# A change to a kernel

A Trainium2 kernel in raw Bass. Each change is traced through the code before it is run; then its result is given, and at the end why.

## The inputs

From the reference program:

~~~python
D_MODEL = 1024
BATCH = 1
SEQ = 256
DEPTH = 2
HEAD_DIM = 64
N_SB = 6
N_DSA = 6
N_IDX = 8
IDX_DIM = 64
TOPK_MAX = 256
N_HG = 4
HG_DK = 128
HG_DV = 64
D_FF = 4 * D_MODEL
ROPE_THETA = 500000.0
ROT_DIM = HEAD_DIM // 4
Q_BLOCK = 128
HG_CHUNK = 64
EPS = 1e-6
F_MIN = 1e-12
NEG = -1e30
W_SB = N_SB * HEAD_DIM
W_DSA = N_DSA * HEAD_DIM
W_HF = N_HG * HG_DK
W_HV = N_HG * HG_DV
IDX_SCALE = (IDX_DIM * N_IDX) ** -0.5
SPLITS = (W_SB, W_SB, W_SB,
          W_DSA, HEAD_DIM, HEAD_DIM,
          N_IDX * IDX_DIM, IDX_DIM, N_IDX,
          W_HF, W_HF, W_HV, W_HV,
          D_MODEL, D_MODEL, D_MODEL)
D_IN = sum(SPLITS)
N_MIXERS = 2
N_HY_LAYERS = (DEPTH + 1) // 2
N_AT_LAYERS = DEPTH // 2
D_MIX = D_MODEL
MEM_LEN = 256
MEM_HEADS = 4
D_MEM = MEM_HEADS * HEAD_DIM
D_MAIN = D_MIX - D_MEM
N_Q_HEADS = D_MAIN // HEAD_DIM
N_KV_HEADS = 4
GQA_GROUP = N_Q_HEADS // N_KV_HEADS
GRID_W = 64
ROPE_THETA_2 = 10000.0
ROPE_AXIS_DIM = HEAD_DIM // 2
HY_ORDER = 2
HY_SHORT = 3
def setup_inputs(seed=0):
    out = dict(first_inputs(seed))
    for name, value in second_inputs(seed + 1).items():
        if name != "x":
            out[name + "_2"] = value
    return out
def setup_inputs(seed=0):
    import zlib
    import numpy as np
    out = dict(_drawn_inputs(seed))
    spreads = {}
    factors = {'qn_dsa': 8.0,
     'kn_dsa': 8.0,
     'hgrn_lb': 3.936,
     'hgrn_onorm': 5.246,
     'ffn_norm_g_2': 3.47,
     'mem_norm_g_2': 8.0,
     'final_norm_g_2': 2.868,
     'hy_filt_b1_2': 5.543,
     'hy_filt_b2_2': 7.032,
     'hy_filt_freq_2': 8.0,
     'at_q_norm_g_2': 8.0,
     'at_k_norm_g_2': 8.0}
    for name, (base, spread) in spreads.items():
        noise = np.random.default_rng([zlib.crc32(name.encode()), seed]).standard_normal(out[name].shape)
        drawn = base * np.exp(spread * noise) if base else spread * noise
        out[name] = __import__('jax').numpy.asarray(drawn.astype(out[name].dtype))
    for name, factor in factors.items():
        out[name] = (out[name] * factor).astype(out[name].dtype)
    return out
~~~

## The kernel

This version passes the check below. Parts that the changes do not touch are left out, as marked.

~~~python
import math
from contextlib import ExitStack, contextmanager
import numpy as np
import concourse.bass as bass
from concourse import mybir
F32 = mybir.dt.float32
I32 = mybir.dt.int32
ALU = mybir.AluOpType
ACT = mybir.ActivationFunctionType
AX = mybir.AxisListType.X
P = 128
T = 256
NT = T // P
D = 1024
ND = D // P
DEPTH = 2
HD = 64
EPS = 1e-6
NEG = -1e30
N_SB = N_DSA = 6
N_IDX = 8
K_TOP = min(256, T // 4)
N_HG = 4
HG_DK = 128
D_FF = 4 * D
ROT = HD // 4
F_MIN = 1e-12
IDX_SCALE = (HD * N_IDX) ** -0.5
C_SQ, C_SK, C_SV = 0, 384, 768
C_DSA = 1152
W_DSA = 384 + 64 + 64 + 512 + 64 + 8
C_HQ = C_DSA + W_DSA
C_HI = C_HQ + 1024
C_GATE = C_HI + 512
D_IN = C_GATE + 3 * D
NBLK = 17
HG_LEVELS = (128, 64, 32, 16, 8, 4, 2, 1)
MASKED = (16, 8, 4, 2, 1, 0)
D_MAIN = 768
NM = D_MAIN // P
N_QH, N_KV, N_MEM = 12, 4, 4
N_EXP = 16
CAP = 2 * T // N_EXP
E_FF = 768
N_FEAT = 33
FILT = 64
ORD = 2
NC2 = ORD * D_MAIN
SLOTS = 6
SLOT = 3072
TINY = -3.0e38
class Signal:
    def __init__(self, prog, name, start=0):
        self.prog, self.name, self.count = prog, name, start
        self.sem = prog.nc.alloc_semaphore(name)
        prog.signals.append(self)
    def mark(self):
        return Mark(self, self.count, self.prog.loop)
class Mark:
    def __init__(self, signal, count, loop):
        self.signal, self.count, self.loop = signal, count, loop
    def value(self):
        loop = self.loop
        if loop is None:
            return self.count
        per = loop.per.get(self.signal.name, 0)
        if loop.closed:
            return self.count + (loop.n - 1) * per
        return loop.reg * per + self.count if per else self.count
class Loop:
    def __init__(self, name, n, per):
        self.name, self.n, self.per, self.closed, self.reg = name, n, per, False, None
class Engine:
    def __init__(self, prog, eng, name):
        self.prog, self.eng, self.name = prog, eng, name
        self.sig = Signal(prog, "s_" + name)
        self.seen = {}
    def __call__(self, *marks):
        for m in marks:
            if m is None:
                continue
# ... lines 82 to 90 left out
    def done(self, inst, signal=None):
        s = signal or self.sig
        inst.then_inc(s.sem, 1)
        s.count += 1
        return s.mark()
    @property
    def last(self):
        return self.sig.mark()
class Program:
    def __init__(self, nc, per_iteration):
# ... lines 101 to 111 left out
        self.ring = nc.alloc_sbuf_tensor("ring", [P, SLOTS, SLOT], F32)
        self.units = self.units_used = 0
        self.psum = nc.alloc_psum_tensor("psum", [P, 4, 2, 512], F32)
        self.free_marks = [[] for _ in range(4)]
        self.free_order = [0, 1, 2, 3]
    def meet(self):
        marks = [e.sig.mark() for e in self.engines] + [self.used.mark()]
        for e in self.engines:
            e(*[m for m in marks if m.count])
        self.free_marks = [[] for _ in range(4)]
    @contextmanager
    def loop_of(self, name, n):
        loop = Loop(name, n, self.per_iteration.get(name, {}))
        start = {s.name: s.count for s in self.signals}
        with self.nc.Fori(0, n) as i:
            loop.reg = i
            self.loop = loop
            self.meet()
            yield i
        self.loop = None
        gave = {s.name: s.count - start.get(s.name, 0) for s in self.signals}
        gave = {k: v for k, v in gave.items() if v}
        if name in self.per_iteration:
            assert gave == self.per_iteration[name]
        self.per_iteration[name] = gave
        loop.per, loop.closed = gave, True
        for s in self.signals:
            s.count += (n - 1) * gave.get(s.name, 0)
        self.units_used += (n - 1) * gave.get("used", 0)
    def dma(self, engine, name, pairs, *after):
        s = Signal(self, f"in_{name}")
        engine(*after)
        for to, of in pairs:
            engine.eng.dma_start(to, of).then_inc(s.sem, 16)
            s.count += 16
        return s.mark()
    def unit(self, src, rows, cols):
        slot = self.units % SLOTS
        need = Mark(self.used, self.units_used + 1, self.loop)
        self.sp(need)
        s = self.landed[slot]
        view = self.ring[:, slot, 0:rows * cols].rearrange("p (c n) -> p c n", c=rows)
        self.nc.sync.dma_start(view, src.rearrange("(c p) n -> p c n", p=P)).then_inc(s.sem, 16)
        s.count += 16
        self.units += 1
        self.units_used += 1
        return view, s.mark()
    def take(self):
        i = self.free_order.pop(0)
        self.pe(*self.free_marks[i])
        return i, self.psum[:, i, :, :]
    def give(self, i, *marks):
        self.free_marks[i] = list(marks)
        self.free_order.append(i)
class Kernel:
    def __init__(self, nc, per_iteration, ins, consts, out, probe=None):
        self.nc, self.ins, self.c, self.out = nc, ins, consts, out
        self.prog = Program(nc, per_iteration)
        p = self.prog
        self.PE, self.A, self.V, self.G = p.pe, p.act, p.dve, p.pool
        self.probes = probe
        self.room, self.names = ExitStack(), {}
    def probe(self, name, ap, *after):
        if self.probes is not None:
            o = self.nc.dram_tensor("dbg_" + name, tuple(ap.shape), F32, kind="ExternalOutput").ap()
            self.probes.append("dbg_" + name)
            m = self.prog.dma(self.G, "dbg_" + name, [(o, ap)], *after)
            self.G(m)
    def sb(self, name, shape, dt=F32):
        self.names[name] = self.names.get(name, 0) + 1
        name += f"_{self.names[name]}" if self.names[name] > 1 else ""
        return self.room.enter_context(self.nc.sbuf_tensor(name, shape, dt))
    def flat(self, t):
        return t[:, :, :].rearrange("p a b -> p (a b)")
    @contextmanager
    def scope(self):
        outer = self.room
        with ExitStack() as self.room:
            yield
            self.prog.meet()
        self.room = outer
    def rstd(self, ss, n, out, after):
        V, A = self.V, self.A
        V(after)
        m = V.done(V.eng.tensor_scalar(out, ss, 1.0 / n, EPS, ALU.mult, ALU.add))
        A(m)
        m = A.done(A.eng.activation(out, out, ACT.Sqrt))
        V(m)
        return V.done(V.eng.reciprocal(out, out))
    def normed_rows(self, x, xn, *after):
        V, A = self.V, self.A
        A(*after)
        V(*after)
        for tt in range(NT):
# ... lines 206 to 213 left out
    def turned(self, xn, xT, gain, *after):
        PE, A, V, p = self.PE, self.A, self.V, self.prog
        PE(*after, self.m_ident)
        marks = []
        for c in range(0, ND, 4):
            i, ps = p.take()
# ... lines 220 to 226 left out
            for k in range(4):
                o, s = xT[:, c + k, :], ps[:, k // 2, (k % 2) * T:(k % 2) * T + T]
                g = gain[:, c + k:c + k + 1]
                if k // 2:
                    a = A.done(A.eng.activation(o, s, ACT.Copy, scale=g))
                else:
                    v = V.done(V.eng.tensor_scalar(o, s, g, None, ALU.mult))
            p.give(i, a, v)
            marks = [a, v]
        return marks
    def unit(self, src, rows, cols):
        u, m = self.prog.unit(src, rows, cols)
        self.PE(m)
        return u
    def project_T(self, src, xT, cols, evacuate):
        PE, p = self.PE, self.prog
        u = self.unit(src, ND, cols)
        n = cols // P
        i, ps = p.take()
# ... lines 246 to 252 left out
        p.give(i, *evacuate(n, flat, m))
    def project(self, src, xT, cols, evacuate):
        PE, p = self.PE, self.prog
        u = self.unit(src, ND, cols)
        i, ps = p.take()
        for tt in range(NT):
            for d in range(ND):
                last = PE.eng.matmul(ps[:, tt, 0:cols], xT[:, d, tt * P:(tt + 1) * P], u[:, d, :],
                                     start=d == 0, stop=d == ND - 1)
        m = PE.done(last, p.used)
        p.give(i, *evacuate(ps[:, :, 0:cols], m))
    def copy_to(self, dst, engine=None, scale=None):
        at = [0]
        def evacuate(n, ps, m):
            o = dst[:, at[0]:at[0] + n, :]
            at[0] += n
            return [self.copy(o, ps, m, engine, scale)]
        return evacuate
    def copy(self, o, i, m, engine=None, scale=None):
        engine = engine or self.A
        engine(m)
        if engine is self.A:
            r = engine.done(engine.eng.activation(o, i, ACT.Copy, scale=1.0 if scale is None else scale))
        elif scale is None:
            r = engine.done(engine.eng.tensor_copy(o, i))
        else:
            r = engine.done(engine.eng.tensor_scalar(o, i, scale, None, ALU.mult))
        self.m_copy = r
        return r
    def accumulate(self, srcs, lhsT, x, after):
        PE, V, p = self.PE, self.V, self.prog
# ... lines 284 to 287 left out
        k, nk = 0, sum(r for _, r in srcs)
        for src, rows in srcs:
            u = self.unit(src, rows, D)
            for r in range(rows):
                for tt in range(NT):
# ... lines 293 to 298 left out
        V(m)
        marks = []
        for tt in range(NT):
            marks.append(V.done(V.eng.tensor_tensor(x[:, tt, :], x[:, tt, :],
                                                    pair[tt].rearrange("p a b -> p (a b)"), ALU.add)))
        p.give(i, marks[0])
        p.give(j, marks[1])
        return marks
    def row_panels(self, w, n):
        out, at = [], 0
        while at < n:
            r = min(3, n - at)
            out.append((w[at * P:(at + r) * P, :], r))
            at += r
        return out
    def setup(self):
        p, c, ins, sb = self.prog, self.c, self.ins, self.sb
        PE, A, V, G = self.PE, self.A, self.V, self.G
# ... lines 317 to 326 left out
        for name in ("norm_mix", "norm_mlp", "hgrn_lb", "mix_norm_g_2", "ffn_norm_g_2", "mem_norm_g_2"):
            a = ins[name]
            n = math.prod(a.shape) // P
            flat = a.rearrange("a (b p) -> (a b) p", p=P) if len(a.shape) == 2 else a.rearrange("(b p) -> b p", p=P)
            rows.append((at, n, flat))
            self.col[name] = at
# ... lines 333 to 351 left out
    def gains(self, name, l=0):
        at = self.col[name] + l * ND
        return self.par[:, 0, at:at + ND]
    def block1_memory(self):
        sb, p, c, A, G = self.sb, self.prog, self.c, self.A, self.G
# ... lines 357 to 364 left out
        self.rot = self.dT[:, 0:4, 0:NBLK * 8]
        self.score = sb("score", [P, NT, T])
        self.work = sb("work", [P, NT, T])
        self.top8 = sb("top8", [P, NT, 8])
        self.small = sb("small", [P, 64])
        self.big1 = self.xn[:, :, :].rearrange("p a (b t) -> p (a b) t", t=T)[:, 0:6, :]
        self.big2 = sb("big2", [P, 6, T])
        self.hqT = sb("hqT", [P, N_HG, T])
        self.hkT = sb("hkT", [P, N_HG, T])
        self.hbT = sb("hbT", [P, N_HG, T])
        self.hw = self.gate[:, 3 * ND:3 * ND + N_HG, :]
        self.hw2 = self.gate[:, 3 * ND + N_HG:4 * ND, :]
        self.hvg = sb("hvg", [P, NT, 512])
        self.att = sb("att", [P, N_HG, 384])
        self.ones = sb("ones", [P, T])
        self.negu = sb("negu", [P, P])
        self.negone = sb("negone", [P, P])
        self.strict = sb("strict", [P, P])
        self.lvl = sb("lvl", [P, len(MASKED), 32])
        self.rc = sb("rc", [P, NT, NBLK * 8])
        self.rsn = sb("rsn", [P, NT, NBLK * 8])
        self.m_c1 = p.dma(G, "consts1", [
            (self.negu[:, :], c["negu"]), (self.strict[:, :], c["strict"]),
            (self.lvl[:, :, :], c["levels"]), (self.rc[:, :, :], c["dsa_cos"]),
            (self.rsn[:, :, :], c["dsa_sin"])])
        V = self.V
        V.done(V.eng.memset(self.negone[:, :], -1.0))
        V.done(V.eng.memset(self.ones[:, :], 1.0))
        self.m_set1 = V.done(V.eng.memset(self.att[:, :, :], 0.0))
        self.gcur = sb("gcur", [P, 2 * ND])
        self.lb = sb("lb", [P, DEPTH, N_HG])
        self.lbc = sb("lbc", [P, 2, N_HG])
        self.qkg = sb("qkg", [P, 2, HD])
        self.og = sb("og", [P, 1])
        at = self.col["hgrn_lb"]
        a = [self.par[:, 0, at + l * N_HG:at + (l + 1) * N_HG] for l in range(DEPTH)]
        s = self.small
        V(self.m_par)
        V.done(V.eng.tensor_tensor(s[:, 0:4], a[0], a[1], ALU.max))
        V(V.last)
        V.done(V.eng.tensor_tensor(s[:, 4:8], a[0], s[:, 0:4], ALU.subtract))
        m = V.done(V.eng.tensor_tensor(s[:, 8:12], a[1], s[:, 0:4], ALU.subtract))
        A(m)
        m = A.done(A.eng.activation(s[:, 4:12], s[:, 4:12], ACT.Exp))
        V(m)
        V.done(V.eng.tensor_tensor(s[:, 12:16], s[:, 4:8], s[:, 8:12], ALU.add))
        V(V.last)
        V.done(V.eng.reciprocal(s[:, 12:16], s[:, 12:16]))
        V(V.last)
        V.done(V.eng.tensor_tensor(s[:, 4:8], s[:, 4:8], s[:, 12:16], ALU.mult))
        V.done(V.eng.tensor_tensor(s[:, 8:12], s[:, 8:12], s[:, 12:16], ALU.mult))
        V(V.last)
        V.done(V.eng.tensor_tensor(s[:, 16:20], s[:, 4:8], s[:, 8:12], ALU.add))
        V.done(V.eng.tensor_tensor(self.lb[:, 0, :], s[:, 4:8], s[:, 4:8], ALU.subtract))
        V(V.last)
        V.done(V.eng.tensor_tensor(self.lb[:, 1, :], s[:, 16:20], s[:, 4:8], ALU.subtract))
    def layer_vectors(self, l):
        p, V, G, ins = self.prog, self.V, self.G, self.ins
        par, ds = self.par, bass.ds
        qk = [(self.qkg[:, k, :], ins[n][ds(l, 1), :].broadcast_to((P, HD)))
              for k, n in enumerate(("qn_dsa", "kn_dsa"))]
        og = [(self.og[h * HD:(h + 1) * HD, :], ins["hgrn_onorm"][ds(l, 1), :].rearrange("a d -> d a"))
              for h in range(2)]
        self.m_lv = p.dma(G, "layer_vectors", qk + og)
        V.done(V.eng.tensor_copy(self.gcur[:, 0:ND], par[:, 0, ds(self.col["norm_mix"] + l * ND, ND)]))
        V.done(V.eng.tensor_copy(self.gcur[:, ND:], par[:, 0, ds(self.col["norm_mlp"] + l * ND, ND)]))
        V.done(V.eng.tensor_copy(self.lbc[:, 0, :], self.lb[:, ds(l, 1), :].rearrange("p a b -> p (a b)")))
        V(V.last)
        self.m_cur = V.done(V.eng.tensor_scalar(self.lbc[:, 1, :], self.lbc[:, 0, :], -1.0, 1.0, ALU.mult, ALU.add))
    def sb_scores(self, c):
        PE, A, V, p = self.PE, self.A, self.V, self.prog
        PE(self.m_sqk)
        i, ps = p.take()
        for h in range(2):
            r = slice(h * HD, (h + 1) * HD)
            PE.eng.matmul(ps[:, h, 0:T], self.skT[r, c, 0:P], self.sqT[r, c, :], start=True,
                          stop=False, skip_group_check=True)
            last = PE.eng.matmul(ps[:, h, T:T + P], self.skT[r, c, P:T], self.sqT[r, c, P:T],
                                 start=False, stop=False, skip_group_check=True)
        m = PE.done(last)
        z = ps[:, :, 0:384]
        e = self.big1[:, 3 * (c % 2):3 * (c % 2) + 3, :].rearrange("p a b -> p (a b)").rearrange("p (h n) -> p h n", h=2)
        A(m, self.sb_free[c % 2])
        for f, src, kw in ((ACT.Abs, z, {}), (ACT.Exp, e, {"scale": -1.0}), (ACT.Ln, e, {"bias": 1.0})):
            m = A.done(A.eng.activation(e, src, f, **kw))
            A(m)
        V(m, self.m_c1)
        V.done(V.eng.scalar_tensor_tensor(out=e, in0=z, scalar=0.0, in1=e, op0=ALU.max, op1=ALU.add))
        V(V.last)
        for h in range(2):
            d = e[:, h, :].rearrange("p (a b) -> p a b", a=3)[:, 0:3:2, :]
            m = V.done(V.eng.tensor_tensor(d, d, self.strict[:, :].unsqueeze(1).broadcast_to((P, 2, P)),
                                           ALU.mult))
        self.sb_state[c] = (i, ps, e, m)
    def sb_weights(self, c):
        PE, A, G = self.PE, self.A, self.G
        i, ps, e, m = self.sb_state[c]
        PE(m, self.m_set1)
        for h in range(2):
            PE.eng.matmul(ps[:, h, 0:384], self.negu[:, :], e[:, h, :], start=False, stop=False,
                          skip_group_check=True)
            last = PE.eng.matmul(ps[:, h, P:T], self.negone[:, :], e[:, h, T:384], start=False,
                                 stop=True, skip_group_check=True)
        m = PE.done(last)
        A(m)
        m = A.done(A.eng.activation(e, ps[:, :, 0:384], ACT.Exp))
        self.prog.give(i, m)
        G(m)
        for h in range(2):
            d = e[:, h, :].rearrange("p (a b) -> p a b", a=3)[:, 0:3:2, :]
            m = G.done(G.eng.affine_select(out=d, in_=d, compare_op=ALU.is_gt, fill=0.0, base=0,
                                           pattern=[[0, 2], [1, P]], channel_multiplier=-1))
        self.sb_state[c] = (e, m)
    def sb_values(self, c, sb_oT):
        PE, p = self.PE, self.prog
        e, m = self.sb_state[c]
        PE(m, self.m_sv)
        i, ps = p.take()
        for h in range(2):
            o, f = slice(h * HD, (h + 1) * HD), slice((2 * c + h) * HD, (2 * c + h + 1) * HD)
            PE.eng.matmul(ps[o, h, 0:T], self.sv[:, 0, f], e[:, h, 0:T], start=True, stop=False,
                          skip_group_check=True)
            last = PE.eng.matmul(ps[o, h, P:T], self.sv[:, 1, f], e[:, h, T:384], start=False,
                                 stop=True, skip_group_check=True)
        m = PE.done(last)
        self.sb_free[c % 2] = m
        for h in range(2):
            o = slice(h * HD, (h + 1) * HD)
            m = self.copy(sb_oT[o, c, :], ps[o, h, 0:T], m, self.V)
        p.give(i, m)
        return m
    def branch(self, k, w, nrow, oT, after):
        PE, V, G, p = self.PE, self.V, self.G, self.prog
        PE(*after)
        u = self.unit(w, nrow, D)
        for f in range(0, ND, 4):
            i, ps = p.take()
            for q in range(4):
                for r in range(nrow):
                    last = PE.eng.matmul(ps[:, q // 2, (q % 2) * T:(q % 2) * T + T],
                                         u[:, r, (f + q) * P:(f + q + 1) * P], oT[:, r, :],
                                         start=r == 0, stop=r == nrow - 1)
            m = PE.done(last, p.used if f + 4 == ND else None)
            V(m, self.m_gate)
            y = ps.rearrange("p a (b t) -> p (a b) t", t=T)
            g = self.gate[:, k * ND + f:k * ND + f + 4, :]
            if k == 0:
                m = V.done(V.eng.tensor_tensor(self.mixT[:, f:f + 4, :], y, g, ALU.mult))
            else:
                m = V.done(V.eng.tensor_tensor(g, y, g, ALU.mult))
                G(m, self.m_mix.get(f))
                m2 = self.m_mix[f] = G.done(G.eng.tensor_tensor(self.mixT[:, f:f + 4, :], self.mixT[:, f:f + 4, :], g, ALU.add))
            p.give(i, m)
        return m if k == 0 else m2
    def dsa_rows(self):
        V, G = self.V, self.G
# ... lines 521 to 526 left out
        V(V.last)
        m = V.done(V.eng.tensor_reduce(self.small[:, 0:14], sq.rearrange("p (x e) -> p x e", e=HD), AX, ALU.add))
        m = self.rstd(self.small[:, 0:14], HD, self.small[:, 16:30], m)
        V(m)
        r = self.small[:, 16:30].rearrange("p (a h) -> p a h", a=2)
        for tt in range(NT):
            V.done(V.eng.tensor_tensor(qk[:, tt], qk[:, tt], r[:, tt].unsqueeze(2).broadcast_to((P, 7, HD)), ALU.mult))
        V(V.last)
        for tt in range(NT):
# ... lines 536 to 542 left out
        for tt in range(NT):
# ... lines 544 to 551 left out
            V.done(V.eng.tensor_tensor(x1, t[0], t[1], ALU.subtract))
            m = V.done(V.eng.tensor_tensor(x2, t[2], t[3], ALU.add))
            V(m)
        dup = sq[:, 0:512].rearrange("p (a k h e) -> p a k h e", a=2, k=2, h=2)
        for tt in range(NT):
# ... lines 557 to 560 left out
    def dsa_turn(self):
        PE, p, d = self.PE, self.prog, self.dsa
        PE(self.m_rows)
        dup = self.dup
        def src(j, tt):
            if j < 3:
                return d[:, tt, j * P:(j + 1) * P]
            if j in (3, 8):
                return dup[:, tt, 0 if j == 3 else 1].rearrange("p h e -> p (h e)")
            return d[:, tt, 512 + (j - 4) * P:512 + (j - 3) * P]
        order = [4, 5, 6, 7, 8, 0, 1, 2, 3]
        for g in range(0, 9, 4):
            js = order[g:g + 4]
            i, ps = p.take()
            for q, j in enumerate(js):
                for tt in range(NT):
                    last = PE.eng.transpose(ps[:, q // 2, (q % 2) * T + tt * P:(q % 2) * T + tt * P + P],
                                            src(j, tt), self.ident[:, :])
            m = PE.done(last)
            flat = ps.rearrange("p a (b t) -> p (a b) t", t=T)
# ... lines 581 to 589 left out
        self.m_dT = done[-1]
    def dsa_index(self, tt):
        PE, A, V, G, p = self.PE, self.A, self.V, self.G, self.prog
        n = (tt + 1) * P
        PE(self.m_dT)
        sc = self.score[:, tt, 0:n]
        hs = 4 if tt else 8
        first = True
        for h0 in range(0, N_IDX, hs):
            i, ps = p.take()
            for j in range(h0, h0 + hs):
                r = slice((j % 2) * HD, (j % 2 + 1) * HD)
                k = (j - h0) // 2
                last = PE.eng.matmul(ps[:, j % 2, k * n:(k + 1) * n],
                                     self.dT[r, 4 + j // 2, tt * P:(tt + 1) * P], self.dT[r, 8, 0:n],
                                     start=True, stop=True)
            m = PE.done(last)
            rel = self.big1[:, 0:4, :].rearrange("p a b -> p (a b)")
            A(m, self.m_rel)
            m = A.done(A.eng.activation(rel, ps.rearrange("p a b -> p (a b)"), ACT.Relu))
            p.give(i, m)
            V(m)
            for j in range(h0, h0 + hs):
                k = (j % 2) * (hs // 2) + (j - h0) // 2
                w = self.dsa[:, tt, 1088 + j:1089 + j]
                if first:
                    m = V.done(V.eng.tensor_scalar(sc, rel[:, k * n:(k + 1) * n], w, None, ALU.mult))
                else:
                    V(m)
                    m = V.done(V.eng.scalar_tensor_tensor(out=sc, in0=rel[:, k * n:(k + 1) * n], scalar=w, in1=sc,
                                                          op0=ALU.mult, op1=ALU.add))
                first = False
            self.m_rel = m
        G(m)
        self.m_sc[tt] = G.done(G.eng.affine_select(out=sc, in_=sc, compare_op=ALU.is_ge, fill=NEG, base=tt * P,
                                                   pattern=[[-1, n]], channel_multiplier=1))
    def dsa_select(self):
        V = self.V
        V(*self.m_sc)
        for r in range(K_TOP // 8):
            for tt in range(NT):
                n = (tt + 1) * P
                src = self.score if r == 0 else self.work
                V(self.m_mr[tt])
                self.m_mr[tt] = V.done(V.eng.max(out=self.top8[:, tt, :], in_=src[:, tt, 0:n]))
            for tt in range(NT):
                n = (tt + 1) * P
                src = self.score if r == 0 else self.work
                V(self.m_mr[tt])
                self.m_mr[tt] = V.done(V.eng.match_replace(
                    out=self.work[:, tt, 0:n], in_to_replace=self.top8[:, tt, :],
                    in_values=src[:, tt, 0:n], imm_value=TINY))
        for tt in range(NT):
            n = (tt + 1) * P
            w, s = self.work[:, tt, 0:n], self.score[:, tt, 0:n]
            V(self.m_mr[tt])
            V.done(V.eng.tensor_scalar(w, w, 2 * NEG, None, ALU.is_lt))
            V(V.last)
            V.done(V.eng.scalar_tensor_tensor(out=w, in0=s, scalar=0.5 * NEG, in1=w, op0=ALU.is_gt, op1=ALU.mult))
            V(V.last)
            m = V.done(V.eng.tensor_scalar(w, w, -NEG, NEG, ALU.mult, ALU.add))
        self.m_bias = m
    def dsa_attend(self, tt):
        PE, A, V, p = self.PE, self.A, self.V, self.prog
        n = (tt + 1) * P
        bias = self.work[:, tt, 0:n]
        lg = self.big1[:, :, 0:n] if tt else self.big1[:, 0:3, :].rearrange("p a (b n) -> p (a b) n", n=P)
        slots = [0, 2, 1, 3, 4, 5] if tt else [0, 2, 4, 1, 3, 5]
        PE(self.m_dT)
        V(self.m_bias, self.m_lg)
        for group in ([[0, 2, 1, 3], [4, 5]] if tt else [[0, 2, 4, 1, 3, 5]]):
            i, ps = p.take()
            k = len(group) // 2
            for q, h in enumerate(group):
                r = slice((h % 2) * HD, (h % 2 + 1) * HD)
                last = PE.eng.matmul(ps[:, h % 2, (q % k) * n:(q % k + 1) * n],
                                     self.dT[r, h // 2, tt * P:(tt + 1) * P], self.dT[r, 3, 0:n], start=True, stop=True)
            m = PE.done(last)
            V(m)
            for b in range(2):
                s0 = slots.index(group[b * k])
                m = V.done(V.eng.scalar_tensor_tensor(
                    out=lg[:, s0:s0 + k, :], in0=ps[:, b, 0:k * n].rearrange("p (a n) -> p a n", n=n),
                    scalar=HD ** -0.5, in1=bias.unsqueeze(1).broadcast_to((P, k, n)), op0=ALU.mult, op1=ALU.add))
            p.give(i, m)
        V(V.last)
        s = self.small
        V.done(V.eng.tensor_reduce(s[:, 32:38], lg, AX, ALU.max))
        V(V.last)
        m = V.done(V.eng.tensor_scalar(s[:, 32:38], s[:, 32:38], -1.0, None, ALU.mult))
# ... lines 680 to 711 left out
    def ptv(self, kt):
        return self.big2[:, 3 * kt:3 * kt + 3, :].rearrange("p a b -> p (a b)").rearrange("p (h n) -> p h n", h=2)
    def hg_gates(self):
        A, V = self.A, self.V
        q, k, b = self.hqT, self.hkT, self.hbT
        V(self.m_hf)
        for h in range(N_HG):
            m = V.done(V.eng.tensor_scalar(b[:, h, :], k[:, h, :], self.lbc[:, 1, h:h + 1], self.lbc[:, 0, h:h + 1],
                                           ALU.mult, ALU.add))
        V(m)
        V.done(V.eng.tensor_scalar(k[:, :, :], b[:, :, :], -1.0, 1.0, ALU.mult, ALU.add))
        m = V.done(V.eng.tensor_scalar(self.hw[:, :, :], b[:, :, :], F_MIN, None, ALU.max))
        A(m)
        m = A.done(A.eng.activation(self.hw[:, :, :], self.hw[:, :, :], ACT.Ln))
        V(m, self.m_set1)
        for h in range(N_HG):
            m = V.done(V.eng.tensor_tensor_scan(b[:, h, :], self.ones[:, :], self.hw[:, h, :], 0.0, ALU.mult, ALU.add))
        self.m_b = m
    def hg_level(self, m_, w, free):
        A, V = self.A, self.V
        def halves(t):
            v = t[:, :, :].rearrange("p h t -> p (h t)").rearrange("p (n a m) -> p n a m", a=2, m=m_)
            return v[:, :, 0, :], v[:, :, 1, :]
# ... lines 735 to 746 left out
    def hg_big(self):
        PE, V, p = self.PE, self.V, self.prog
        for m_ in HG_LEVELS[:3]:
# ... lines 750 to 754 left out
            for s0 in range(0, T, 2 * m_):
                st, r = s0 // P, s0 % P
                t0 = s0 + m_
                col = t0 if st == 0 else T + t0 - P
                for h in range(N_HG):
                    last = PE.eng.matmul(ps[r:r + m_, st, h * P:h * P + m_], w[:, h, s0:s0 + m_], w[:, h, t0:t0 + m_],
# ... lines 761 to 769 left out
    def hg_small(self):
        PE, V, p = self.PE, self.V, self.prog
        part = self.gatebuf
        for g in range(0, len(MASKED), 3):
            i, ps = p.take()
            j = None
            for q, m_ in enumerate(MASKED[g:g + 3]):
                if m_:
# ... lines 778 to 781 left out
                    lw = rw = w
                else:
                    lw, rw = self.hkT, self.hqT
                    PE(self.m_b, self.m_hq)
                if q == 2:
                    j, ps2 = p.take()
                bank = ps[:, q, :] if q < 2 else ps2[:, 0, :]
                for h in range(N_HG):
                    for blk in range(T // 32):
# ... lines 791 to 806 left out
        for lv in range(1, len(MASKED)):
            V.done(V.eng.tensor_tensor(part[:, 0, 0:256], part[:, 0, 0:256], part[:, lv, 0:256], ALU.add))
            V(V.last)
        for r in range(4):
            q = slice(32 * r, 32 * r + 32)
            for st in range(2):
                col = 32 * r + (T if st else 0)
                m = V.done(V.eng.tensor_copy(self.att[q, :, col:col + 32],
                                             part[q, 0, 0:256].rearrange("p (h a t) -> p h a t", a=2, t=32)[:, :, st, :]))
        self.m_att = m
    def hg_out(self):
        PE, A, V, p = self.PE, self.A, self.V, self.prog
        PE(self.m_att, self.m_hvg)
        i, ps = p.take()
        for tt in range(NT):
            for h in range(N_HG):
                for kt in range(tt + 1):
                    col = tt * P if kt == 0 else T
                    last = PE.eng.matmul(ps[:, tt, h * HD:(h + 1) * HD], self.att[:, h, col:col + P],
                                         self.hvg[:, kt, h * HD:(h + 1) * HD], start=kt == 0, stop=kt == tt)
# ... lines 827 to 833 left out
        s = self.small
        m = V.done(V.eng.tensor_reduce(s[:, 48:56], sq.rearrange("p a (h e) -> p (a h) e", e=HD), AX, ALU.add))
        m = self.rstd(s[:, 48:56], HD, s[:, 56:64], m)
        V(m)
# ... lines 838 to 847 left out
        m = self.copy(self.hg_oT[:, :, :].rearrange("p a b -> p (a b)"), ps[:, 0, :], m, self.A, scale=self.og[:, 0:1])
        p.give(i, m)
        return m
    def mlp(self, l, ds):
        A, V, G, p, ins = self.A, self.V, self.G, self.prog, self.ins
        xn = self.normed_rows(self.x, self.xn, *self.m_xs)
        ready = self.turned(self.xn, self.xT, self.gcur[:, ND:], *xn)
        self.PE(*ready)
        hid, at = self.gate, [0]
        self.hid_marks = []
        def evacuate(n, ps, m):
            o = hid[:, at[0]:at[0] + n, :]
            at[0] += n
            A(m)
            m = A.done(A.eng.activation(o, ps, ACT.Relu))
            V(m)
            self.hid_marks.append(V.done(V.eng.tensor_tensor(o, o, o, ALU.mult)))
            return [m]
        w = ins["w_up"][ds(l, 1), :, :].rearrange("a d n -> (a d) n")
        for c in range(0, D_FF, 384):
            n = min(384, D_FF - c)
            self.project_T(w[:, c:c + n], self.xT, n, evacuate)
        w = ins["w_down"][ds(l, 1), :, :].rearrange("a d n -> (a d) n")
        self.m_xs = self.accumulate(self.row_panels(w, D_FF // P), hid, self.x, [self.hid_marks[-1]])
    def block1(self):
        p, ins, A, V, PE = self.prog, self.ins, self.A, self.V, self.PE
        self.block1_memory()
        self.gatebuf = self.mixT[:, 0:len(MASKED), :]
        self.hg_oT = self.skT[:, 0:2, :]
        self.dsa_oT = self.sqT[:, :, :]
        A(self.m_x)
        V(self.m_x)
        ds = bass.ds
        with p.loop_of("layers", DEPTH) as l:
            self.sb_state, self.sb_free = {}, [None, None]
            self.hw_free = [None, None]
            self.m_sc, self.m_mr = [None] * NT, [None] * NT
            self.m_rel = self.m_lg = self.m_pt = None
            self.m_mix = {}
            self.layer_vectors(l)
            xn = self.normed_rows(self.x, self.xn)
            V(self.m_cur)
            A(self.m_cur)
            ready = self.turned(self.xn, self.xT, self.gcur[:, 0:ND], *xn)
            PE(*ready)
            w = ins["w_in"][ds(l, 1), :, :].rearrange("a d n -> (a d) n")
            xT = self.xT
            self.project_T(w[:, C_SQ:C_SQ + 384], xT, 384, self.copy_to(self.sqT, scale=HD ** -0.5))
            self.project_T(w[:, C_SK:C_SK + 384], xT, 384, self.copy_to(self.skT))
            self.m_sqk = self.m_copy
            def evac(dst):
                def f(ps, m):
                    self.m_ev = self.copy(dst, ps, m)
                    return [self.m_ev]
                return f
            self.project(w[:, C_SV:C_SV + 384], xT, 384, evac(self.sv[:, :, :]))
            self.m_sv = self.m_ev
            self.sb_scores(0)
            for c in range(0, W_DSA, 384):
                n = min(384, W_DSA - c)
                self.project(w[:, C_DSA + c:C_DSA + c + n], xT, n, evac(self.dsa[:, :, c:c + n]))
                if c == 0:
                    self.sb_weights(0)
                    self.sb_scores(1)
                elif c == 384:
                    self.sb_values(0, self.oT)
                    self.sb_weights(1)
            self.m_dsa = self.m_ev
            self.sb_scores(2)
            self.sb_values(1, self.oT)
            self.dsa_rows()
            at = [0]
            def hqf(n, ps, m):
# ... lines 921 to 924 left out
                for k, j in enumerate(js):
                    dst = (self.hqT if j < N_HG else self.hkT)[:, j % N_HG, :]
                    self.m_hf = A.done(A.eng.activation(dst, ps[:, k, :], ACT.Sigmoid))
                for k, j in enumerate(js):
# ... lines 929 to 942 left out
            def silu_hg(ps, m):
                A(m)
                V(m)
                a = A.done(A.eng.activation(self.hvg[:, :, 256:512], ps, ACT.Sigmoid))
                V(a)
                self.m_hvg = V.done(V.eng.tensor_tensor(self.hvg[:, :, 256:512], ps, self.hvg[:, :, 256:512], ALU.mult))
                return [self.m_hvg]
# ... lines 950 to 955 left out
            def gates(n, ps, m):
                A(m)
                o = self.gate[:, gate_at[0]:gate_at[0] + n, :]
                gate_at[0] += n
                self.m_gate = A.done(A.eng.activation(o, ps, ACT.Sigmoid))
                return [self.m_gate]
            def gate_unit(k):
                c, n = ((0, 384), (384, 384), (768, 256))[k % 3]
                c += C_GATE + (k // 3) * D
                self.project_T(w[:, c:c + n], xT, n, gates)
# ... lines 966 to 984 left out
    def block2_memory(self):
        sb, p, ins, c = self.sb, self.prog, self.ins, self.c
        G, V, PE = self.G, self.V, self.PE
# ... lines 988 to 1000 left out
        p, ins, A, V, PE = self.prog, self.ins, self.A, self.V, self.PE
# ... lines 1002 to 1013 left out
    def attend_scores(self, k, tt, qT, kT, scale):
        PE, A, V, p = self.PE, self.A, self.V, self.prog
# ... lines 1016 to 1022 left out
        mx, sm = s[:, 8 * k:8 * k + 4], s[:, 16 + 8 * k:20 + 8 * k]
        V.done(V.eng.tensor_reduce(mx, ps.rearrange("p a (b n) -> p (a b) n", n=T), AX, ALU.max))
        V(V.last)
        m = V.done(V.eng.tensor_scalar(mx, mx, -scale, None, ALU.mult))
# ... lines 1027 to 1036 left out
        PE, A, V, p = self.PE, self.A, self.V, self.prog
# ... lines 1038 to 1064 left out
    def attend(self, jobs):
        out, held = [], None
        for n, job in enumerate(jobs + [None]):
            new = None
            if job:
                tt, qT, kT, v, oT = job
                new = (n % 2, tt, v, oT, self.attend_scores(n % 2, tt, qT, kT, HD ** -0.5))
            if held:
                out = self.attend_values(*held)
            held = new
        return out
    def half(self, h):
        return slice((h % 2) * HD, (h % 2 + 1) * HD)
    def cross_jobs(self, i):
        return [(tt, lambda h: self.cqT[self.half(h), h // 2, :],
                 lambda h: self.mkT[self.half(h), i, h // 2, :],
                 lambda kt, h: self.mv[:, i, kt, h * HD:(h + 1) * HD], self.mainT[:, NM:NM + 2, :])
                for tt in range(NT)]
    def sine(self, ps, bias, freq, h, tmp, m):
        A, V = self.A, self.V
        big = 1.5 * 2.0 ** 23
        hi = 6.28125
        V(m)
        V.done(V.eng.tensor_scalar(h, ps, bias, freq, ALU.add, ALU.mult))
        V(V.last)
        V.done(V.eng.tensor_scalar(tmp, h, 1 / (2 * math.pi), big, ALU.mult, ALU.add))
        V(V.last)
        V.done(V.eng.tensor_scalar(tmp, tmp, big, None, ALU.subtract))
        for part in (hi, 2 * math.pi - hi):
            V(V.last)
            V.done(V.eng.scalar_tensor_tensor(out=h, in0=tmp, scalar=-part, in1=h, op0=ALU.mult, op1=ALU.add))
        V(V.last)
        lim = 3.1415925
        m = V.done(V.eng.tensor_scalar(h, h, lim, -lim, ALU.min, ALU.max))
        A(m)
        return A.done(A.eng.activation(h, h, ACT.Sin))
    def hyena_filters(self):
        p, ins, c, sb = self.prog, self.ins, self.c, self.sb
        PE, A, V, G = self.PE, self.A, self.V, self.G
        with self.scope():
# ... lines 1105 to 1128 left out
            V(m)
            for w, src, b, dst in ((w1, featsT, 0, h1), (w2, h1, 1, h2)):
                i, ps = p.take()
                m = PE.done(PE.eng.matmul(ps[0:FILT, 0, 0:T], w[:, :], src[:, :], start=True, stop=True))
                m = self.sine(ps[0:FILT, 0, 0:T], vec[:, b:b + 1], vec[:, 2:3], dst[:, :], tmp[:, :], m)
                p.give(i, m)
# ... lines 1135 to 1137 left out
            for o in range(ORD):
                for q in range(2):
# ... lines 1140 to 1159 left out
                    V(m)
                    m = V.done(V.eng.tensor_scalar(rn[:, :], ps[:, 0, 0:384], 1e-6, None, ALU.add))
                    p.give(i, m)
                    V(m)
                    V.done(V.eng.reciprocal(rn[:, :], rn[:, :]))
                    V.done(V.eng.tensor_tensor(hs[:, :, blk], taps[:, :, 0, :], taps[:, :, 1, :], ALU.add))
                    m_taps = V.done(V.eng.tensor_tensor(hd[:, :, blk], taps[:, :, 0, :], taps[:, :, 1, :], ALU.subtract))
                    V(m_taps)
# ... lines 1168 to 1170 left out
            V(m)
            m = V.done(V.eng.tensor_tensor(hs[0:1, 0, :], hs[0:1, 0, :], skip, ALU.add))
            PE(m)
            for fc in range(4):
                src = hs if fc < 2 else hd
                for q in range(0, 4, 2):
                    i, ps = p.take()
                    for b in range(2):
                        for tt in range(NT):
                            last = PE.eng.matmul(ps[:, b, 0:384], self.dft[:, tt, fc * P:(fc + 1) * P],
                                                 src[:, tt, (q + b) * 384:(q + b + 1) * 384], start=tt == 0, stop=tt == 1)
                    m = PE.done(last)
                    o = self.spec[:, fc, q * 384:(q + 2) * 384].rearrange("p (b n) -> p b n", b=2)
                    m = self.copy(o, ps[:, :, 0:384], m, A if q else V)
                    p.give(i, m)
            V(*[e.last for e in (A, V)])
# ... lines 1187 to 1199 left out
    def spectrum(self, z, zf, m):
        PE, A, V, p = self.PE, self.A, self.V, self.prog
        PE(*m)
        marks = []
        for fc in range(4):
            i, ps = p.take()
# ... lines 1206 to 1211 left out
            p.give(i, m)
            marks.append(m)
        return marks
    def filtered(self, o, zf, pf, tmp, marks):
        V, G = self.V, self.G
        k = slice(o * D_MAIN, (o + 1) * D_MAIN)
        sp = self.spec
        V(*marks)
        G(*marks)
        G(V.last)
        mg = [G.done(G.eng.tensor_tensor(tmp[:, f, :], zf[:, 2 + f, :], sp[:, 2 + f, k], ALU.mult)) for f in range(2)]
# ... lines 1223 to 1229 left out
        V(V.last)
        return V.done(V.eng.tensor_tensor(pf[1], pf[1], tmp, ALU.add))
    def hyena(self):
        p, ins, sb = self.prog, self.ins, self.sb
        PE, A, V, G = self.PE, self.A, self.V, self.G
        NU = 3 * NM
        with self.scope():
# ... lines 1237 to 1254 left out
            def streams(c0):
                def f(n, ps, m):
# ... lines 1257 to 1261 left out
                    for j in (1, 2):
                        for k in range(c0, c0 + n):
                            V(V.last)
                            uc_marks[k] = V.done(V.eng.scalar_tensor_tensor(
                                out=ucT[:, k, :], in0=uT[:, k, j:j + T], scalar=sw[:, j * NU + k:j * NU + k + 1],
                                in1=ucT[:, k, :], op0=ALU.mult, op1=ALU.add))
                    return [m]
                return f
# ... lines 1270 to 1326 left out
    def gqa(self):
        p, ins, sb = self.prog, self.ins, self.sb
        PE, A, V, G = self.PE, self.A, self.V, self.G
        NH = N_QH + N_KV
        W = (NH + N_KV) * HD
        with self.scope():
# ... lines 1333 to 1353 left out
            V(m_qkv, m_in)
            marks = []
            for tt in range(NT):
                x = qkv[:, tt, 0:NH * HD]
# ... lines 1358 to 1361 left out
                V(V.last)
                m = V.done(V.eng.tensor_reduce(self.st[:, 32:48], sq.rearrange("p (h e) -> p h e", e=HD), AX, ALU.add))
                m = self.rstd(self.st[:, 32:48], HD, self.st[:, 48:64], m)
                V(m)
# ... lines 1366 to 1378 left out
                V.done(V.eng.tensor_tensor(v[:, 0], t[0], t[1], ALU.subtract))
                V.done(V.eng.tensor_tensor(v[:, 1], t[2], t[3], ALU.add))
                V(V.last)
                marks.append(V.done(V.eng.tensor_copy(dup[:, tt], x3[:, N_QH:NH].unsqueeze(2).broadcast_to((P, N_KV, 2, HD)))))
            PE(*marks)
            srcs = [lambda tt, c=c: qkv[:, tt, c * P:(c + 1) * P] for c in range(NM)]
            srcs += [lambda tt, c=c: dup[:, tt, c].rearrange("p a b -> p (a b)") for c in range(N_KV)]
            dst = [qT[:, c, :] for c in range(NM)] + [kT[:, c, :] for c in range(N_KV)]
            for g, n in ((0, 4), (4, 2), (6, 4)):
# ... lines 1388 to 1391 left out
                m = PE.done(last)
                o = qT[:, g:g + n, :] if g < NM else kT[:, g - NM:g - NM + n, :]
                m = self.copy(o, ps.rearrange("p a (b t) -> p (a b) t", t=T)[:, 0:n, :], m)
                p.give(i, m)
# ... lines 1396 to 1403 left out
    def experts(self, i):
        p, ins, sb = self.prog, self.ins, self.sb
        PE, A, V, G = self.PE, self.A, self.V, self.G
        NG = N_EXP // 4
        with self.scope():
            aff = sb("aff", [P, NT, N_EXP])
            affT = sb("affT", [N_EXP, T])
            work = sb("work2", [N_EXP, T])
            slot = sb("slot", [N_EXP, T])
            ones = sb("ones3", [N_EXP, T])
            top8 = sb("top8b", [N_EXP, 8])
            slots = sb("slots", [P, NT, N_EXP])
            pick = sb("pick", [P, NT, N_EXP * CAP])
# ... lines 1417 to 1440 left out
            lg = ps[:, 0, 0:NT * N_EXP].rearrange("p (a e) -> p a e", a=NT)
            V.done(V.eng.tensor_reduce(s[:, 0:NT], lg, AX, ALU.max))
            V(V.last)
            m = V.done(V.eng.tensor_tensor(af, lg, s[:, 0:NT].unsqueeze(2).broadcast_to((P, NT, N_EXP)), ALU.subtract))
# ... lines 1445 to 1447 left out
            V(m)
            V.done(V.eng.tensor_reduce(s[:, 4:4 + NT], af, AX, ALU.add))
            V(V.last)
            V.done(V.eng.reciprocal(s[:, 4:4 + NT], s[:, 4:4 + NT]))
# ... lines 1452 to 1461 left out
            for r in range(CAP // 8):
                src = affT if r == 0 else work
                V(V.last)
                V.done(V.eng.max(out=top8[:, :], in_=src[:, :]))
# ... lines 1466 to 1502 left out
    def expert_group(self, i, g, ds, pick, pick_g, shareT, share_g, xgT, sig, hid, hidT, y, gain):
        p, ins = self.prog, self.ins
        PE, A, V = self.PE, self.A, self.V
# ... lines 1506 to 1524 left out
        ky, py = p.take()
# ... lines 1526 to 1578 left out
        for tt in range(NT):
# ... lines 1580 to 1587 left out
    def block2(self):
        self.block2_memory()
        self.memory_kv()
        self.hyena()
        self.experts(0)
        self.gqa()
        self.experts(1)
    def finish(self):
        p, V, A = self.prog, self.V, self.A
# ... lines 1597 to 1610 left out
    def run(self):
        self.setup()
        with self.scope():
            self.block1()
        self.block2()
        self.finish()
        self.room.close()
_DRAM_CONSTS = ("ident", "negu", "strict", "levels", "dsa_cos", "dsa_sin")
def constants():
# ... lines 1620 to 1637 left out
    cos, sin = (np.tile(g(ang.astype(np.float64))[:, None, :], (1, NBLK, 1)) for g in (np.cos, np.sin))
# ... lines 1639 to 1659 left out
    pos = np.stack([np.repeat(np.arange(T // 64), 64), np.tile(np.arange(64), T // 64)], 1).astype(f)
# ... lines 1661 to 1665 left out
OUT = "out_0_dram"
def build(new_bass, arrays):
    per_iteration = {}
    for _ in range(2):
        nc = new_bass()
        aps = {n: nc.dram_tensor(n, a.shape, F32, kind="ExternalInput").ap() for n, a in arrays.items()}
        ins = {n[3:]: a for n, a in aps.items() if n.startswith("in_")}
        consts = {n[6:]: a for n, a in aps.items() if n.startswith("const_")}
        out = nc.dram_tensor(OUT, (1, T, D), F32, kind="ExternalOutput").ap()
        Kernel(nc, per_iteration, ins, consts, out).run()
    return nc
def kernel(**inputs):
    import concourse.bacc as bacc
    from concourse.bass_utils import run_bass_kernel_spmd
    arrays = {f"in_{n}": np.ascontiguousarray(a) for n, a in inputs.items()}
    arrays |= {f"const_{n}": a for n, a in constants().items()}
    nc = build(lambda: bacc.Bacc("TRN2", target_bir_lowering=False, num_devices=1), arrays)
    r = run_bass_kernel_spmd(nc, [arrays], core_ids=[0])
    return r.results[0][OUT]
~~~

## The check

Each version is built for the chip and then run in the instruction-level simulator with its race detector on. The run must end, and the outputs must be finite and agree with the reference within bounds. A version can fail by a data race, a semaphore race, a deadlock, NaN or inf, wrong values, a read of memory that it has not written, or a refusal by the build. The simulator fills memory that was never written with NaN and refuses most reads of bytes that still belong to an earlier tile.

## Change 1, to the kernel above

~~~diff
--- before.py
+++ after.py
@@ -396,6 +396,8 @@
         self.lbc = sb("lbc", [P, 2, N_HG])
         self.qkg = sb("qkg", [P, 2, HD])
         self.og = sb("og", [P, 1])
+        self.idle = sb("idle", [P, 1])
+        self.m_idle = G.done(G.eng.memset(self.idle[:, :], 0.0))
         at = self.col["hgrn_lb"]
         a = [self.par[:, 0, at + l * N_HG:at + (l + 1) * N_HG] for l in range(DEPTH)]
         s = self.small
@@ -431,6 +433,10 @@
         V.done(V.eng.tensor_copy(self.lbc[:, 0, :], self.lb[:, ds(l, 1), :].rearrange("p a b -> p (a b)")))
         V(V.last)
         self.m_cur = V.done(V.eng.tensor_scalar(self.lbc[:, 1, :], self.lbc[:, 0, :], -1.0, 1.0, ALU.mult, ALU.add))
+    def held_back(self, t, *marks):
+        G = self.G
+        G(*marks, self.m_idle)
+        self.m_idle = G.done(G.eng.tensor_tensor(t, t, t, ALU.add))
     def sb_scores(self, c):
         PE, A, V, p = self.PE, self.A, self.V, self.prog
         PE(self.m_sqk)
@@ -469,7 +475,7 @@
         A(m)
         m = A.done(A.eng.activation(e, ps[:, :, 0:384], ACT.Exp))
         self.prog.give(i, m)
-        G(m)
+        self.held_back(self.idle[:, :], m)
         for h in range(2):
             d = e[:, h, :].rearrange("p (a b) -> p a b", a=3)[:, 0:3:2, :]
             m = G.done(G.eng.affine_select(out=d, in_=d, compare_op=ALU.is_gt, fill=0.0, base=0,
@@ -620,29 +626,33 @@
                                                           op0=ALU.mult, op1=ALU.add))
                 first = False
             self.m_rel = m
-        G(m)
+        self.held_back(self.idle[:, :], m)
         self.m_sc[tt] = G.done(G.eng.affine_select(out=sc, in_=sc, compare_op=ALU.is_ge, fill=NEG, base=tt * P,
                                                    pattern=[[-1, n]], channel_multiplier=1))
     def dsa_select(self):
         V = self.V
+        step = self.topk_step
+        V.eng.sem_clear(step)
         V(*self.m_sc)
+        V.done(V.eng.tensor_copy(self.top8[:, 0, 0:1], self.score[:, 0, 0:1]))
+        n_step = 0
         for r in range(K_TOP // 8):
+            src = self.score if r == 0 else self.work
+            for tt in range(NT):
+                if r:
+                    V.eng.wait_ge(step, n_step - 1)
+                V.eng.max(out=self.top8[:, tt, :], in_=src[:, tt, 0:(tt + 1) * P]).then_inc(step, 1)
+                n_step += 1
             for tt in range(NT):
                 n = (tt + 1) * P
-                src = self.score if r == 0 else self.work
-                V(self.m_mr[tt])
-                self.m_mr[tt] = V.done(V.eng.max(out=self.top8[:, tt, :], in_=src[:, tt, 0:n]))
-            for tt in range(NT):
-                n = (tt + 1) * P
-                src = self.score if r == 0 else self.work
-                V(self.m_mr[tt])
-                self.m_mr[tt] = V.done(V.eng.match_replace(
-                    out=self.work[:, tt, 0:n], in_to_replace=self.top8[:, tt, :],
-                    in_values=src[:, tt, 0:n], imm_value=TINY))
+                V.eng.wait_ge(step, n_step - 1)
+                V.eng.match_replace(out=self.work[:, tt, 0:n], in_to_replace=self.top8[:, tt, :],
+                                    in_values=src[:, tt, 0:n], imm_value=TINY).then_inc(step, 1)
+                n_step += 1
+        V.eng.wait_ge(step, n_step)
         for tt in range(NT):
             n = (tt + 1) * P
             w, s = self.work[:, tt, 0:n], self.score[:, tt, 0:n]
-            V(self.m_mr[tt])
             V.done(V.eng.tensor_scalar(w, w, 2 * NEG, None, ALU.is_lt))
             V(V.last)
             V.done(V.eng.scalar_tensor_tensor(out=w, in0=s, scalar=0.5 * NEG, in1=w, op0=ALU.is_gt, op1=ALU.mult))
@@ -878,10 +888,11 @@
         A(self.m_x)
         V(self.m_x)
         ds = bass.ds
+        self.topk_step = p.nc.alloc_semaphore("topk_step")
         with p.loop_of("layers", DEPTH) as l:
             self.sb_state, self.sb_free = {}, [None, None]
             self.hw_free = [None, None]
-            self.m_sc, self.m_mr = [None] * NT, [None] * NT
+            self.m_sc = [None] * NT
             self.m_rel = self.m_lg = self.m_pt = None
             self.m_mix = {}
             self.layer_vectors(l)
~~~

### Trace

1. The hunks in order.
 - `block1_memory`: new SBUF tile `idle` [P, 1], a Pool memset of it, and the mark `m_idle`.
 - New method `held_back(t, *marks)`: a Pool wait, then a Pool add of `t` to itself in place.
 - `sb_weights`: `G(m)` becomes `held_back(idle, m)`.
 - `dsa_index`: `G(m)` becomes `held_back(idle, m)`.
 - `dsa_select`: the top-k rounds leave the engine signal for a raw semaphore `topk_step`, cleared once per pass. A one-column `tensor_copy` into `top8[:, 0, 0:1]` is added, and the `m_mr` waits go.
 - `block1`: allocates `topk_step` before the loop and drops the `m_mr` list.

2. The `idle` tile. The first writer is `G.eng.memset(self.idle[:, :], 0.0)`, in `block1_memory`, before the loop. The first reader is `held_back` in `sb_weights(0)`, which waits on `self.m_idle`. The value stays 0 + 0 = 0, so it is finite. The add is fp32 in SBUF, and Pool already runs `tensor_tensor` in `branch`. The tile holds 4 bytes per partition. Part of the memory list is left out, so no total can be formed, but the growth is tiny.

3. Does `m_idle` go wrong across loop trips? The loop body is traced once. Its first `held_back` carries the mark made outside the loop, whose value is an absolute count. On trip 2 that wait is already met, so the last add of trip 1 is not covered by it. However, `loop_of` runs `self.meet()` inside the `Fori` body before `yield`, and there every engine in `self.engines` waits for the marks of all of these, Pool's own included. Within a trip, each `held_back` waits on the mark of the one before. The chain closes at `self.meet()`.

4. Do the selects still follow their producers? In `sb_weights`, `G(*marks, self.m_idle)` puts ScalarE's mark ahead of the add on the Pool queue, and the two `affine_select` instructions come later on that queue. A wait that has passed on the sequencer also stands before the later instructions. The selects touch `e`, not `idle`, so they need nothing from the add. In `dsa_index`, `m` is the last VectorE mark and is passed likewise. `self.m_sc[tt]` is still the mark of the select. The extra Pool increments change the per-trip counts, but `build` runs twice, records `gave`, and asserts it only on the second build, so both agree.

5. The counts of `topk_step`. `K_TOP = min(256, 64) = 64`, so there are 8 rounds with 4 increments each, 32 in all.
 - r=0: max tt0 gives 1 and max tt1 gives 2. match_replace tt0 waits for 1 and gives 3; match_replace tt1 waits for 2 and gives 4.
 - r=1: max tt0 has `n_step` 4, waits for 3 (match_replace tt0) and gives 5. max tt1 waits for 4 and gives 6. match_replace tt0 waits for 5, tt1 for 6, giving 7 and 8.
 - r=4: the count starts at 16; max tt0 waits for 15, which is match_replace tt0 of r=3.
 - r=7: the count starts at 28; the waits are 27, 28, 29, 30, and the end is 32.
 Each wait names the instruction two back, which is the same `tt`. That covers `work` read after write, `top8` read after write, and the reuse of `top8` after match_replace has read it. The final `wait_ge(step, 32)` covers the `work` reads in the bias loop.

6. Can different increments meet one wait? All increments come from VectorE, whose queue is strict FIFO, as the Trainium skill's PSUM page states. The removed code waited the same way: match_replace tt0 waited for max tt0 with max tt1 already behind it on the same signal. No other engine touches `topk_step`.

7. Can the clear collide? On trip 2, `sem_clear(step)` is on VectorE after trip 1's `wait_ge(step, 32)` on the same engine, so all 32 increments have landed and no wait is open. The new increments are issued after the clear in the same stream. On trip 1 the semaphore has no earlier use. No deadlock appears either, since each value waited for is given by an instruction issued earlier.

8. The removed `m_mr` waits were None at r=0 and are replaced at every later place by step 5. Other uses of `m_mr` in left-out lines of `block1` cannot be seen. VectorE signal counts drop by 32 and gain 1 per trip; the two-build scheme takes that up.

9. The added copy: `V.done(V.eng.tensor_copy(self.top8[:, 0, 0:1], self.score[:, 0, 0:1]))`. Its input is ready because `V(*self.m_sc)` precedes it. What does its output meet? The next engine instruction is max at r=0, tt=0, writing `out=self.top8[:, tt, :]`, whose first column holds the same bytes. The only wait in that spot is `if r: V.eng.wait_ge(step, n_step - 1)`, skipped for r=0. The copy increments VectorE's own signal, and nothing waits on that before the max. The two writes of `top8[:, 0, 0]` therefore have no semaphore between them.

10. Does the engine order them by itself? The skill's VectorE page says that a Vector instruction not held may start before its predecessor ends, and that the DRAIN is no data-visibility fence; its measured case is read after write. Both instructions start in quadrant 0, so the start-quadrant rule gives no reason to hold the max. The skill does not state a completion guarantee for two writes to the same bytes. FIFO start order makes a wrong final value unlikely: the copy is one element, while the max must first scan 128. The exposure is thus to the race detector rather than to values.

11. Does another line order the pair? The later wait for 1 in match_replace tt0 comes after the max, and `top8` is read only there. The `wait_ge` for tt=0 at r=1 is too late. No printed line closes the overlap.

12. Weighing: the idle chain, the semaphore arithmetic and the clear all close. The unordered pair on `top8[:, 0, 0:1]` remains, present on both trips. If the detector takes VectorE's queue order as enough for write after write, the version passes with right values; if it demands a semaphore there, it reports a data race. The forecast leans to the race, with real doubt.

Verdict before the run: it fails with a data race (chance of passing: 42 in 100).

### Result

The version failed with a data race.

~~~text
RaceCondition: Single-core race (core 0)
WRITE(top8) without proper synchronization with prior op WRITE(top8) which is DVE instruction #100, but this WRITE is only synchronized with DVE instructions through #95.
Prior Instruction I-1179 : DVE TensorCopy wait:S[s_pool]>=R[DVE_tmp_1176] out=[dt.float32@top8_set:[[16, 128], [1, 1]]] in=[dt.float32@score_set:[[512, 128], [1, 1]]]  update:S[s_dve]++1
Current Instruction I-1180 : DVE Max out=[dt.float32@top8_set:[[16, 128], [1, 8]]] in=[dt.float32@score_set:[[512, 128], [1, 128]]]  update:S[topk_step]++1
~~~

## Trying a fix

Step 9 found this pair: I-1179 is the `tensor_copy` into `top8[:, 0, 0:1]`, DVE instruction #100; I-1180 is the first `V.eng.max`, synchronized with DVE only through #95. The repair must supply a wait on the copy's `s_dve` increment before the max.

~~~diff
--- before.py
+++ after.py
@@ -636,4 +636,5 @@
         V(*self.m_sc)
         V.done(V.eng.tensor_copy(self.top8[:, 0, 0:1], self.score[:, 0, 0:1]))
+        V(V.last)
         n_step = 0
         for r in range(K_TOP // 8):
~~~

The copy's increment must arrive before the first max starts, so both writes of `top8` are ordered on each trip. No increment is added, so the 32 counts of `topk_step` and the recorded `s_dve` count stay as they are, and no space is used. The remaining risk is a second fault further on, at the second trip's `sem_clear` or in the Pool chain; both appear ordered by the wait for 32 and by `meet`. Chance of passing: 88 in 100.

The patched version passed the check.

The run confirms that the pair on `top8` was the fault and that nothing else fails the check; the patched version was not run on a chip. The added wait cures it and keeps the whole change, giving up only the overlap of the copy with the first max. The cause's "must supply a wait on the copy's `s_dve` increment" is too narrow: the copy could raise `topk_step` and be waited on there.

## Why change 1 failed

By the message, a VectorE write over the bytes of an earlier VectorE write needs a wait covering the earlier one or an explicit drain between them; queue order does not count there. Before the change the trip's first max had no earlier write of `top8` in that trip, and `meet` covered the last trip.

Chip harm is unclear: the Trainium skill's VectorE page reports stale reads between two VectorE instructions with no semaphore, while the message here names two writes and no wrong value. A one-element copy landing after the max seems unlikely.

The trace in hindsight. The forecast before the first run was right, and step 9 decided it. The result settles the doubt left in steps 10 and 12: the checker does demand a wait or an explicit drain between two VectorE writes of the same bytes. Step 8 is false at "The removed `m_mr` waits were None at r=0": that is so only before the two maxes. At r=0 each match_replace waited on the mark of its max, which the new waits for 1 and 2 replace, so the verdict does not change. Step 8 also left open other uses of `m_mr` in left-out lines; the patched version passed without the list.

To carry over. When an instruction is added to the VectorE queue, check every other instruction that touches the same bytes, where at least one of the two writes them: the later of the two must stand behind a wait that covers the earlier one, directly or through other waits, or, if both are on VectorE, behind an explicit drain between them. A second write on VectorE counts too.
